# A change to a kernel

A Trainium2 kernel in Tile for eight cores. Each change is traced through the code before it is run; then its result is given, and at the end why.

## The inputs

From the reference program:

~~~python
D_MODEL = 1024
BATCH = 1
SEQ = 256
DEPTH = 2
HEAD_DIM = 64
N_HEADS_A = D_MODEL // (2 * HEAD_DIM)
N_HEADS_B = D_MODEL // (2 * HEAD_DIM)
N_KV_B = max(1, N_HEADS_B // 4)
GROUP_B = N_HEADS_B // N_KV_B
MIX_WIDTH = (N_HEADS_A + N_HEADS_B) * HEAD_DIM
DILATED_CONFIGS = ((128, 1), (512, 4), (2048, 16))
SWA_RADIUS = 128
N_BUCKETS = 32
MAX_DISTANCE = 1024
D_FF = ((8 * D_MODEL // 3 + 127) // 128) * 128
PLE_DIM = 256
EPS = 1e-6
QBLOCK = 128
NEG = -1e30
QKV_WIDTHS = (N_HEADS_A * HEAD_DIM, N_HEADS_A * HEAD_DIM, N_HEADS_A * HEAD_DIM,
              N_HEADS_B * HEAD_DIM, N_KV_B * HEAD_DIM, N_KV_B * HEAD_DIM)
QKV_WIDTH = sum(QKV_WIDTHS)
kernel_name = "hybrid_dilated_swa_macaron_encoder"
_drawn_inputs = setup_float32
def setup_float32(seed: int = 0) -> dict:
    key = jax.random.key(0)
    ks = jax.random.split(key, 20)
    f32 = jnp.float32
    def nrm(k, shape):
        return jax.random.normal(k, shape, f32)
    def w(k, shape, fan_in):
        return nrm(k, shape) * fan_in ** -0.5
    def gain(k, shape):
        return 1.0 + 0.05 * nrm(k, shape)
    return {
        "x": nrm(ks[0], (BATCH, SEQ, D_MODEL)),
        "p": nrm(ks[1], (DEPTH, BATCH, SEQ, PLE_DIM)),
        "rel_bias": 0.5 * nrm(ks[2], (N_BUCKETS, N_HEADS_A + N_HEADS_B)),
        "norm_ffn1": gain(ks[3], (DEPTH, D_MODEL)),
        "ffn1_w_in": w(ks[4], (DEPTH, D_MODEL, 2 * D_FF), D_MODEL),
        "ffn1_w_out": w(ks[5], (DEPTH, D_FF, D_MODEL), D_FF),
        "norm_mix": gain(ks[6], (DEPTH, D_MODEL)),
        "w_qkv": w(ks[7], (DEPTH, D_MODEL, QKV_WIDTH), D_MODEL),
        "q_norm_a": gain(ks[8], (DEPTH, HEAD_DIM)),
        "k_norm_a": gain(ks[9], (DEPTH, HEAD_DIM)),
        "q_norm_b": gain(ks[10], (DEPTH, HEAD_DIM)),
        "k_norm_b": gain(ks[11], (DEPTH, HEAD_DIM)),
        "sink_b": 0.5 * nrm(ks[12], (DEPTH, N_HEADS_B)),
        "w_o": w(ks[13], (DEPTH, MIX_WIDTH, D_MODEL), MIX_WIDTH),
        "norm_ffn2": gain(ks[14], (DEPTH, D_MODEL)),
        "ffn2_w_in": w(ks[15], (DEPTH, D_MODEL, 2 * D_FF), D_MODEL),
        "ffn2_w_out": w(ks[16], (DEPTH, D_FF, D_MODEL), D_FF),
        "norm_ple": gain(ks[17], (DEPTH, D_MODEL)),
        "w_ple_gate": w(ks[18], (DEPTH, D_MODEL, D_MODEL), D_MODEL),
        "w_ple_proj": w(ks[19], (DEPTH, PLE_DIM, D_MODEL), PLE_DIM),
    }
def setup_float32(seed=0):
    import zlib
    import numpy as np
    out = dict(_drawn_inputs(seed))
    spreads = {}
    factors = {'norm_mix': 3.77,
     'q_norm_a': 8.0,
     'k_norm_a': 8.0,
     'q_norm_b': 8.0,
     'k_norm_b': 8.0,
     'sink_b': 8.0,
     'norm_ple': 4.935}
    for name, (base, spread) in spreads.items():
        noise = np.random.default_rng([zlib.crc32(name.encode()), seed]).standard_normal(out[name].shape)
        drawn = base * np.exp(spread * noise) if base else spread * noise
        out[name] = __import__('jax').numpy.asarray(drawn.astype(out[name].dtype))
    for name, factor in factors.items():
        out[name] = (out[name] * factor).astype(out[name].dtype)
    return out
def setup_inputs():
    return {k: jnp.asarray(v).astype(jnp.bfloat16) for k, v in setup_float32(0).items()}
~~~

## The kernel

This version passes the check below.

~~~python
import math
import numpy as np
import concourse.bass as bass
import concourse.tile as tile
from concourse import mybir
F = mybir.ActivationFunctionType
A = mybir.AluOpType
AX = mybir.AxisListType
BF = mybir.dt.bfloat16
F32 = mybir.dt.float32
F16 = mybir.dt.float16
I32 = mybir.dt.int32
U16 = mybir.dt.uint16
P = 128
EPS = 1e-6
NEG = -1e30
LW = 136
FF = 352
GROUPS = [list(range(8))]
ALL = ("core_a", "core_b", "hbm")
def input_shard_spec():
    return {
        "ffn1_w_out": (None, ALL, None),
        "ffn2_w_out": (None, ALL, None),
        "w_o": (None, None, ALL),
        "w_ple_gate": (None, None, ALL),
        "w_ple_proj": (None, None, ALL),
    }
def _buckets():
    rel = np.arange(512) - 255
    n = np.abs(rel)
    nf = np.maximum(n, 1).astype(np.float32)
    large = 8 + (np.log(nf / np.float32(8)) / np.float32(math.log(128.0)) * np.float32(8)).astype(np.int32)
    large = np.minimum(large, 15)
    b = np.where(rel > 0, 16, 0) + np.where(n < 8, n, large)
    one = np.zeros((32, 512), np.float32)
    one[b, np.arange(512)] = 1.0
    return one
def _masks():
    i = np.arange(256)[:, None]
    j = np.arange(256)[None, :]
    d = np.abs(i - j)
    n = (d <= 64).astype(np.int32) + ((i - j) % 4 == 0) + ((i - j) % 16 == 0)
    a = np.where(n > 0, np.log(np.maximum(n, 1).astype(np.float64)), NEG)
    b = np.where(d <= 128, 0.0, NEG)
    m = np.stack([a, b], axis=1).astype(np.float32)
    return np.ascontiguousarray(m.reshape(2, 128, 2, 256).transpose(1, 0, 2, 3))
def kernel(tc, ins, outs):
    import contextlib
    import ml_dtypes
    nc = tc.nc
    V, S, T, G, SP = nc.vector, nc.scalar, nc.tensor, nc.gpsimd, nc.sync
    spid = SP.partition_id()
    vpid = V.partition_id()
    bf16 = ml_dtypes.bfloat16
    with contextlib.ExitStack() as es:
        cp = es.enter_context(tc.sbuf_pool(name="const", bufs=1))
        wp = es.enter_context(tc.sbuf_pool(name="weights", bufs=1))
        tp = es.enter_context(tc.sbuf_pool(name="temps", bufs=2))
        ps_gu = es.enter_context(tc.psum_pool(name="ps_gu", bufs=3))
        ps_fo = es.enter_context(tc.psum_pool(name="ps_fo", bufs=2))
        ps_tr = es.enter_context(tc.psum_pool(name="ps_tr", bufs=1))
        ps_sm = es.enter_context(tc.psum_pool(name="ps_sm", bufs=2))
        KINDS = ["a1", "hi", "lo", "ao", "x2", "a2", "xp", "xo"]
        every = {}
        for l in range(2):
            for kd in KINDS:
                dt = {"lo": U16}.get(kd, F16)
                if l == 1 and kd == "xo":
                    dt = BF
                for h in range(2):
                    every[l, kd, h] = cp.tile([P, 8, LW if kd == "lo" else P], dt, name=f"every_{kd}{l}{h}")
        slots = {key: i for i, key in enumerate(every)}
        cc = es.enter_context(
            tc.collective(replica_groups=GROUPS, shared_outs=[e[:] for e in every.values()], sems=len(every))
        )
        PACE = {
            (0, "a1", 0): 1, (0, "a1", 1): 1, (0, "mix", 0): 0, (0, "mix", 1): 17, (0, "ao", 0): 0, (0, "ao", 1): 0,
            (0, "x2", 0): 0, (0, "x2", 1): 8, (0, "a2", 0): 0, (0, "a2", 1): 1, (0, "xp", 0): 0, (0, "xp", 1): 1,
            (0, "xo", 0): 0, (0, "xo", 1): 7, (1, "a1", 0): 1, (1, "a1", 1): 1, (1, "mix", 0): 0, (1, "mix", 1): 15,
            (1, "ao", 0): 0, (1, "ao", 1): 0, (1, "a2", 0): 0, (1, "a2", 1): 0,
        }
        def exchange(key, src, **pattern):
            dst, sem = every[key], cc.sems[slots[key]]
            inc = cc.remote_dma_broadcast_einops(dst[:], src[:], remote_sem=sem, **pattern)
            cc.wait_inc(sem, inc, acquire=[dst[:]])
            return dst
        def gather(l, kd, h, msg):
            return exchange((l, kd, h), msg, repeat="R p f -> S p R f")
        def alltoall(l, kd, h, src):
            return exchange((l, kd, h), src, rearrange="R p S f -> S p R f")
        es.enter_context(tc.manual_schedule())
        pending = []
        SYNC = mybir.DependencyInfo(mybir.DependencyClass.Sync, mybir.DependencyReason.DATA)
        def later(out, src):
            pending.append((out, src))
        def pace(n, after=None):
            for _ in range(min(n, len(pending))):
                out, src = pending.pop(0)
                d = SP.dma_start(out=out, in_=src)
                if after is not None:
                    tc.add_manual_dep(d.ins, after.ins.name, SYNC, reason="pace the loads")
        W = {}
        def load_in(l, f):
            w = W["in", l, f] = wp.tile([P, 8, 2 * FF], BF, name=f"win{l}{f}", tag="win", bufs=3)
            src = ins[f"ffn{f}_w_in"][l].rearrange("(k p) c -> p k c", p=P)
            for g in range(2):
                for k in range(0, 8, 2):
                    later(
                        w[:, k : k + 2, g * FF : (g + 1) * FF],
                        src[:, k : k + 2, bass.ds(spid * FF + g * 2816, FF)],
                    )
        def load_out(l, f):
            w = W["out", l, f] = wp.tile([P, 3, 1024], BF, name=f"wout{l}{f}", tag="wout", bufs=3)
            src = ins[f"ffn{f}_w_out"][l]
            for k in range(3):
                n = min(P, FF - k * P)
                later(w[0:n, k, :], src[k * P : k * P + n, :])
        def load_qkv(l):
            w = W["qkv", l] = wp.tile([P, 8, 384], BF, name=f"wqkv{l}")
            src = ins["w_qkv"][l].rearrange("(k p) c -> p k c", p=P)
            kv = spid // 4
            for j, at in enumerate(
                [spid * 64, spid * 64 + 1536, spid * 64 + 512, kv * 64 + 2048, spid * 64 + 1024, kv * 64 + 2176]
            ):
                later(w[:, :, j * 64 : (j + 1) * 64], src[:, :, bass.ds(at, 64)])
        def load_o(l):
            w = W["o", l] = wp.tile([P, 8, P], BF, name=f"wo{l}")
            for a in range(2):
                later(
                    w[64 * a : 64 * (a + 1), :, :],
                    ins["w_o"][l, 512 * a : 512 * (a + 1)].rearrange("(k p) c -> p k c", p=64),
                )
        def load_gate(l):
            w = W["gate", l] = wp.tile([P, 8, P], BF, name=f"wgate{l}")
            src = ins["w_ple_gate"][l].rearrange("(k p) c -> p k c", p=P)
            for k in range(0, 8, 4):
                later(w[:, k : k + 4, :], src[:, k : k + 4, :])
        def load_pp(l):
            later(pr[:, l], ins["p"][l, 0].rearrange("(t p) c -> p t c", p=P))
            later(wproj[:, l], ins["w_ple_proj"][l].rearrange("(k p) c -> p k c", p=P))
        onehot_d = nc.inline_tensor(_buckets().astype(bf16), name="onehot_const")
        mask_d = nc.inline_tensor(_masks(), name="mask_const")
        ident_d = nc.inline_tensor(np.eye(128, dtype=np.float32).astype(bf16), name="ident_const")
        identf_d = nc.inline_tensor(np.eye(128, dtype=np.float32), name="identf_const")
        ident = cp.tile([P, P], BF, name="ident")
        nrm = cp.tile([64, P], BF, name="nrm")
        rel = cp.tile([32, 16], BF, name="rel")
        onehot = cp.tile([32, 512], BF, name="onehot")
        qg = cp.tile([P, 2], BF, name="qg")
        kg = cp.tile([P, 2], BF, name="kg")
        snk = cp.tile([P, 16], BF, name="snk")
        identf = cp.tile([P, P], F32, name="identf")
        pr = cp.tile([P, 2, 2, 256], BF, name="pr")
        wproj = cp.tile([P, 2, 2, P], BF, name="wproj")
        bias = cp.tile([P, 2, 2, 256], F32, name="bias")
        def load_norm(n, key):
            S.dma_start(
                out=nrm[16 * n : 16 * (n + 1), :], in_=ins[key][:, :].rearrange("l (k p) -> (l k) p", p=P)
            )
        xr = cp.tile([P, 2, 1024], BF, name="xr")
        SP.dma_start(out=xr[:, 0, :], in_=ins["x"][0, 0:P, :])
        S.dma_start(out=ident[:], in_=ident_d[:, :])
        for n, key in enumerate(["norm_ffn1", "norm_mix", "norm_ffn2", "norm_ple"]):
            load_norm(n, key)
        load_in(0, 1)
        pace(4)
        SP.dma_start(out=xr[:, 1, :], in_=ins["x"][0, P : 2 * P, :])
        pace(4)
        load_out(0, 1)
        pace(3)
        SP.dma_start(out=rel[:], in_=ins["rel_bias"][:, :])
        SP.dma_start(out=onehot[:], in_=onehot_d[:, :])
        load_qkv(0)
        pace(len(pending))
        SP.dma_start(out=identf[:], in_=identf_d[:, :])
        for t, nm in ((qg, "q_norm"), (kg, "k_norm")):
            for a, s in enumerate("ab"):
                SP.dma_start(out=t[64 * a : 64 * (a + 1), :], in_=ins[f"{nm}_{s}"][:, :].rearrange("l e -> e l"))
        SP.dma_start(out=snk[:], in_=ins["sink_b"][:, :].flatten().unsqueeze(0).broadcast_to([P, 16]))
        for t in range(2):
            later(bias[:, t], mask_d[:, t])
        load_o(0)
        load_in(0, 2)
        load_out(0, 2)
        load_gate(0)
        load_pp(0)
        load_in(1, 1)
        load_out(1, 1)
        load_qkv(1)
        load_o(1)
        load_in(1, 2)
        load_out(1, 2)
        load_gate(1)
        load_pp(1)
        ones = cp.tile([P, 1], BF, name="ones")
        V.memset(ones[:], 1.0)
        mhalf = cp.tile([P, 4], F32, name="mhalf")
        V.memset(mhalf[:], -0.5)
        qT = cp.tile([P, 2, 2, P], F32, name="qT")
        G.memset(qT[:], 0.0)
        kT = cp.tile([P, 2, P], F32, name="kT")
        ident16 = cp.tile([P, P], F16, name="ident16")
        V.tensor_copy(ident16[:], ident[:])
        gps = ps_tr.tile([P, 64], BF, name="gps", tag="tr")
        T.transpose(gps[:], nrm[:], ident[0:64, 0:64])
        gains = cp.tile([P, 64], F32, name="gains")
        V.tensor_copy(gains[:], gps[:])
        mygain = cp.tile([P, 2], F32, name="mygain")
        for l in range(2):
            V.tensor_copy(mygain[:, l : l + 1], gains[:, bass.ds(vpid + 16 + 8 * l, 1)])
        units = []
        def prescale_later(w, n, l, c0, c1):
            for k in range(8):
                units.append((w, k, 16 * n + 8 * l + k, c0, c1))
        def prescale(n):
            for _ in range(min(n, len(units))):
                w, k, c, c0, c1 = units.pop(0)
                V.tensor_scalar(
                    w[:, k, c0:c1].bitcast(F16), w[:, k, c0:c1], gains[:, c : c + 1], None, op0=A.mult
                )
        resid = [tp.tile([P, P], F32, name="resid", bufs=4) for h in range(2)]
        xT = [cp.tile([P, 8, P], BF, name=f"xT{h}") for h in range(2)]
        def load_x(h):
            for q in range(2):
                xps = ps_fo.tile([P, 4, P], BF, name="xps", tag="fo")
                for k in range(4):
                    c = 4 * q + k
                    T.transpose(xps[:, k, :], xr[:, h, c * P : (c + 1) * P], ident[:])
                if q == 0:
                    S.copy(xT[h][:, 0:4, :], xps[:])
                else:
                    V.tensor_copy(xT[h][:, 4:8, :], xps[:])
        def own_x(h):
            V.tensor_copy(resid[h][:], xT[h][:, bass.ds(vpid, 1), :].squeeze(1))
        def squares(xT):
            sq = tp.tile([P, 8, P], BF, name="sq")
            V.tensor_tensor(sq[:], xT[:], xT[:], op=A.mult)
            return sq
        def row_sums(sq):
            st = ps_sm.tile([P, 1], F32, name="st", tag="sm")
            for k in range(8):
                T.matmul(st[:], lhsT=sq[:, k, :], rhs=ones[:], start=(k == 0), stop=(k == 7))
            return st
        def half_rstd(st):
            v4 = tp.tile([P, 1], F32, name="v4")
            V.tensor_scalar(v4[:], st[:], 4.0 / 1024, 4 * EPS, op0=A.mult, op1=A.add)
            rh = tp.tile([P, 1], F32, name="rh")
            G.tensor_tensor(rh[:], v4[:], mhalf[:, 0:1], op=A.pow)
            return v4, rh
        def ffn_in(l, f, xT, before_gate=None, before_up=None):
            w = W["in", l, f]
            sq = squares(xT)
            g = ps_gu.tile([P, FF], F32, name="g", tag="gu")
            u = ps_gu.tile([P, FF], F32, name="u", tag="gu")
            def mm(c, o, ks):
                for k in ks:
                    T.matmul(
                        o[:], lhsT=xT[:, k, :], rhs=w[:, k, c * FF : (c + 1) * FF].bitcast(F16),
                        start=(k == 0), stop=(k == 7),
                    )
            if before_gate:
                before_gate()
            mm(0, g, range(6))
            st = row_sums(sq)
            mm(0, g, range(6, 8))
            v4, rh = half_rstd(st)
            rq = tp.tile([P, 1], F32, name="rq")
            V.reciprocal(rq[:], v4[:])
            th = tp.tile([P, FF], F32, name="th")
            S.activation(th[:], g[:], F.Tanh, scale=rh[:])
            if before_up:
                before_up()
            a = tp.tile([P, FF], F32, name="a")
            V.scalar_tensor_tensor(a[:], th[:], 1.0, g[:], op0=A.add, op1=A.mult)
            mm(1, u, range(8))
            act = tp.tile([P, FF], F16, name="act")
            V.scalar_tensor_tensor(act[:], a[:], rq[:], u[:], op0=A.mult, op1=A.mult)
            return act
        def ffn_out(l, f, act):
            wo = W["out", l, f]
            tps = ps_tr.tile([P, 3, P], F16, name="tps", tag="tr")
            for k in range(3):
                n = min(P, FF - k * P)
                T.transpose(tps[0:n, k, :], act[:, k * P : k * P + n], ident16[:])
            actT = tp.tile([P, 3, P], F16, name="actT")
            S.copy(actT[:, 0:2, :], tps[:, 0:2, :])
            V.tensor_copy(actT[0:96, 2, :], tps[0:96, 2, :])
            part = tp.tile([P, 8, P], F16, name="part")
            for q in range(2):
                fo = ps_fo.tile([P, 4, P], F32, name="fo", tag="fo")
                for m in range(4):
                    c = (4 * q + m) * P
                    for k in range(3):
                        n = min(P, FF - k * P)
                        T.matmul(
                            fo[:, m, :], lhsT=wo[0:n, k, c : c + P], rhs=actT[0:n, k, :], start=(k == 0), stop=(k == 2)
                        )
                if q == 0:
                    S.copy(part[:, 0:4, :], fo[:])
                else:
                    S.copy(part[:, 4:6, :], fo[:, 0:2, :])
                    last = V.tensor_copy(part[:, 6:8, :], fo[:, 2:4, :])
            return part, last
        def summed(parts):
            s = ps_sm.tile([P, P], F32, name="s", tag="sm")
            for r in range(8):
                T.matmul(s[:], lhsT=ident16[:], rhs=parts[:, r, :], start=(r == 0), stop=(r == 7))
            return s
        def new_resid(h, delta):
            new = tp.tile([P, P], F32, name="resid", bufs=4)
            V.tensor_tensor(new[:], delta[:], resid[h][:], op=A.add)
            resid[h] = new
            return new
        def update(l, kd, h, delta):
            msg = tp.tile([P, P], F16, name="msg", bufs=4)
            last = V.tensor_tensor(msg[:], delta[:], resid[h][:], op=A.add)
            out = gather(l, kd, h, msg)
            new_resid(h, delta)
            pace(PACE.get((l, kd, h), 0), last)
            return out
        def update_mix(l, h, delta):
            new = new_resid(h, delta)
            g = mygain[:, l : l + 1]
            sq = tp.tile([P, P], BF, name="sqo")
            S.activation(sq[:], new[:], F.Square)
            hi = tp.tile([P, P], F16, name="hi")
            V.tensor_scalar(hi[:], new[:], g, None, op0=A.mult)
            xh = gather(l, "hi", h, hi)
            lo = tp.tile([P, LW], U16, name="lo")
            nc.vector.memset(lo[:, P + 2 : LW], 0)
            V.scalar_tensor_tensor(lo[:, 0:P].bitcast(BF), new[:], g, hi[:], op0=A.mult, op1=A.subtract)
            st = ps_sm.tile([P, 1], F32, name="sto", tag="sm")
            T.matmul(st[:], lhsT=sq[:], rhs=ones[:], start=True, stop=True)
            last = S.copy(lo[:, P : P + 2].bitcast(F32), st[:])
            xl = gather(l, "lo", h, lo)
            pace(PACE[l, "mix", h], last)
            return xh, xl
        def qkv_in(l, h, xh, xl):
            w = W["qkv", l]
            o = ps_gu.tile([P, 384], F32, name="o", tag="gu")
            for k in range(7):
                T.matmul(o[:], lhsT=xh[:, k, :], rhs=w[:, k, :], start=(k == 0), stop=False)
            for k in range(8):
                T.matmul(o[:, 0:256], lhsT=xl[:, k, 0:P].bitcast(BF), rhs=w[:, k, 0:256], start=False, stop=False)
            T.matmul(o[:], lhsT=xh[:, 7, :], rhs=w[:, 7, :], start=False, stop=True)
            st = tp.tile([P, 1], F32, name="stm")
            V.tensor_reduce(st[:], xl[:, :, P : P + 2].bitcast(F32).rearrange("p r o -> p o r"), axis=AX.X, op=A.add)
            vx = tp.tile([P, 1], F32, name="vx")
            V.tensor_scalar(vx[:], st[:], 1.0 / 1024, EPS, op0=A.mult, op1=A.add)
            ve = tp.tile([P, 1], F32, name="ve")
            V.tensor_scalar(ve[:], vx[:], EPS, None, op0=A.mult)
            rx = tp.tile([P, 1], F32, name="rx")
            G.tensor_tensor(rx[:], vx[:], mhalf[:, 0:1], op=A.pow)
            sq4 = tp.tile([P, 4, 64], F32, name="sq4")
            S.activation(sq4[:], o[:, 0:256], F.Square)
            ss = tp.tile([P, 4], F32, name="ss")
            V.tensor_reduce(ss[:], sq4[:], axis=AX.X, op=A.add)
            v5 = tp.tile([P, 4], F32, name="v5")
            V.tensor_scalar(v5[:], ss[:], 1.0 / 64, ve[:], op0=A.mult, op1=A.add)
            rs = tp.tile([P, 4], F32, name="rs")
            G.tensor_tensor(rs[:], v5[:], mhalf[:], op=A.pow)
            S.activation(vv[:, h, :], o[:, 256:384], F.Copy, scale=rx[:])
            qk = tp.tile([P, 4, 64], F32, name="qk")
            V.tensor_tensor(
                qk[:],
                o[:, 0:256].rearrange("p (a e) -> p a e", a=4),
                rs[:].unsqueeze(2).broadcast_to([P, 4, 64]),
                op=A.mult,
            )
            return qk
        def qk_transpose(l, h, qk):
            tps = ps_tr.tile([P, 2, P], F32, name="qkt", tag="tr")
            for j in range(2):
                T.transpose(tps[:, j, :], qk[:, 2 * j : 2 * j + 2, :], identf[:])
            V.tensor_scalar(kT[:, h, :], tps[:, 1, :], kgf[:, l : l + 1], None, op0=A.mult)
            for a in range(2):
                r = slice(64 * a, 64 * (a + 1))
                S.activation(qT[r, h, a, :], tps[r, 0, :], F.Copy, scale=qgf[r, l : l + 1])
        def scores(h):
            s = ps_gu.tile([P, 2, 256], F32, name="s", tag="gu")
            for a in range(2):
                T.matmul(s[:, a, :], lhsT=qT[:, h, a, :], rhs=kT[:], start=True, stop=True)
            return s
        def softmax(l, h, s):
            lg = tp.tile([P, 2, 256], F32, name="lg")
            m = tp.tile([P, 2], F32, name="m")
            nm = tp.tile([P, 2], F32, name="nm")
            p = tp.tile([P, 2, 256], F16, name="p")
            den = tp.tile([P, 2], F32, name="den")
            for a in range(2):
                V.tensor_tensor_reduce(
                    out=lg[:, a, :], in0=s[:, a, :], in1=bias[:, h, a, :], scale=1.0, scalar=NEG,
                    op0=A.add, op1=A.max, accum_out=m[:, a : a + 1],
                )
            V.tensor_scalar(nm[:, 0:1], m[:, 0:1], -1.0, None, op0=A.mult)
            V.tensor_scalar(nm[:, 1:2], m[:, 1:2], snkf[:, l : l + 1], -1.0, op0=A.max, op1=A.mult)
            for a in range(2):
                S.activation(
                    p[:, a, :], lg[:, a, :], F.Exp, bias=nm[:, a : a + 1], accum_out=den[:, a : a + 1]
                )
            es_ = tp.tile([P, 1], F32, name="es")
            S.activation(es_[:], nm[:, 1:2], F.Exp, bias=snkf[:, l : l + 1])
            return p, den, es_
        def normalize(p, den, es_):
            V.tensor_tensor(den[:, 1:2], den[:, 1:2], es_[:], op=A.add)
            rd = tp.tile([P, 2], F32, name="rd")
            V.reciprocal(rd[:], den[:])
            dg = tp.tile([P, 2, P], F16, name="dg")
            for a in range(2):
                V.tensor_scalar(dg[:, a, :], ident16[:], rd[:, a : a + 1], None, op0=A.mult)
            return dg
        def attend(l, h, p, dg):
            tps = ps_fo.tile([P, 2, 2, P], F32, name="pt", tag="fo")
            pT = tp.tile([P, 2, 2, P], F16, name="pT")
            for kt in range(2):
                for a in range(2):
                    T.matmul(
                        tps[:, kt, a, :], lhsT=p[:, a, kt * P : (kt + 1) * P], rhs=dg[:, a, :], start=True, stop=True
                    )
            S.copy(pT[:, 0], tps[:, 0])
            V.tensor_copy(pT[:, 1], tps[:, 1])
            o = ps_sm.tile([P, 2, P], F32, name="oT", tag="sm")
            for kt in range(2):
                T.matmul(o[:], lhsT=vv[:, kt, :], rhs=pT[:, kt], start=(kt == 0), stop=(kt == 1))
            msg = tp.tile([P, P], F16, name="msg", bufs=4)
            S.copy(msg[64:128, :], o[64:128, 1, :])
            last = V.tensor_copy(msg[0:64, :], o[0:64, 0, :])
            out = gather(l, "ao", h, msg)
            pace(PACE[l, "ao", h], last)
            return out
        def proj(l, oT):
            w = W["o", l]
            s = ps_sm.tile([P, P], F32, name="wo", tag="sm")
            for r in range(8):
                T.matmul(s[:], lhsT=w[:, r, :], rhs=oT[:, r, :], start=(r == 0), stop=(r == 7))
            return s
        def ple_gate(l, xT):
            w = W["gate", l]
            sq = squares(xT)
            st = row_sums(sq)
            gt = ps_sm.tile([P, P], F32, name="gt", tag="sm")
            for k in range(8):
                T.matmul(gt[:], lhsT=xT[:, k, :], rhs=w[:, k, :].bitcast(F16), start=(k == 0), stop=(k == 7))
            v4, rh = half_rstd(st)
            th = tp.tile([P, P], F32, name="pth")
            S.activation(th[:], gt[:], F.Tanh, scale=rh[:])
            return th
        qgf = cp.tile([P, 2], F32, name="qgf")
        kgf = cp.tile([P, 2], F32, name="kgf")
        snkf = cp.tile([P, 2], F32, name="snkf")
        pph = [[cp.tile([P, P], F32, name=f"pph{l}{h}") for h in range(2)] for l in range(2)]
        tbs = []
        def make_tables():
            V.tensor_scalar(qgf[:], qg[:], 0.125, None, op0=A.mult)
            V.tensor_copy(kgf[:], kg[:])
            for l in range(2):
                V.tensor_copy(snkf[:, l : l + 1], snk[:, bass.ds(vpid + 8 * l, 1)])
            scr = nc.dram_tensor("bias_scratch", [2, P, 512], BF)
            for a in range(2):
                tab = tp.tile([32, P], BF, name="tab")
                V.tensor_copy(tab[:], rel[:, bass.ds(vpid + 8 * a, 1)].broadcast_to([32, P]))
                gp = ps_gu.tile([P, 512], F32, name="gp", tag="gu")
                T.matmul(gp[:], lhsT=tab[:], rhs=onehot[:], start=True, stop=True)
                gs = tp.tile([P, 512], BF, name="gs")
                S.copy(gs[:], gp[:])
                SP.dma_start(out=scr[a], in_=gs[:])
            for a in range(2):
                tb = tp.tile([P, 2, 256], BF, name="tb")
                for t in range(2):
                    src = scr[a]
                    skew = bass.AP(src.tensor, a * P * 512 + 255 - 128 * t, [[511, P], [1, 256]])
                    SP.dma_start(out=tb[:, t, :], in_=skew)
                tbs.append(tb)
        def make_bias():
            for a in range(2):
                V.tensor_tensor(bias[:, :, a, :], bias[:, :, a, :], tbs[a][:], op=A.add)
        def make_pp(l):
            pT = tp.tile([P, 2, 256], BF, name="plT", bufs=1)
            tps = ps_tr.tile([P, 2, 256], BF, name="ptp", tag="tr")
            for k in range(2):
                for t in range(2):
                    T.transpose(tps[:, k, t * P : (t + 1) * P], pr[:, l, t, k * P : (k + 1) * P], ident[:])
            S.copy(pT[:], tps[:])
            for t in range(2):
                o = ps_sm.tile([P, P], F32, name="ppo", tag="sm")
                for k in range(2):
                    T.matmul(
                        o[:], lhsT=pT[:, k, t * P : (t + 1) * P], rhs=wproj[:, l, k, :], start=(k == 0), stop=(k == 1)
                    )
                V.tensor_scalar(pph[l][t][:], o[:], 0.5, None, op0=A.mult)
        H = range(2)
        w = W["in", 0, 1]
        prescale_later(w, 0, 0, 0, FF)
        prescale_later(w, 0, 0, FF, 2 * FF)
        def ready_x1():
            load_x(1)
            prescale(8)
        load_x(0)
        cur = xT
        for l in range(2):
            vv = cp.tile([P, 2, P], F16, name=f"vv{l}")
            if l == 0:
                acts = [ffn_in(l, 1, cur[0], before_gate=lambda: prescale(8), before_up=ready_x1)]
                own_x(0)
                acts.append(ffn_in(l, 1, cur[1]))
                own_x(1)
            else:
                prescale(len(units))
                acts = [ffn_in(l, 1, cur[h]) for h in H]
            parts = []
            for h in H:
                part, last = ffn_out(l, 1, acts[h])
                parts.append(alltoall(l, "a1", h, part))
                pace(PACE[l, "a1", h], last)
            if l == 0:
                make_tables()
            xs = [update_mix(l, h, summed(parts[h])) for h in H]
            if l == 0:
                make_bias()
            qk = [qkv_in(l, h, *xs[h]) for h in H]
            for h in H:
                qk_transpose(l, h, qk[h])
            prescale_later(W["in", l, 2], 2, l, 0, 2 * FF)
            sc = [scores(h) for h in H]
            prescale(2)
            sm = [softmax(l, h, sc[h]) for h in H]
            oT = []
            for h in H:
                dg = normalize(*sm[h])
                oT.append(attend(l, h, sm[h][0], dg))
            prescale(4)
            cur = []
            for h in H:
                cur.append(update(l, "x2", h, proj(l, oT[h])))
            prescale(len(units))
            acts = [ffn_in(l, 2, cur[h]) for h in H]
            parts = []
            for h in H:
                part, last = ffn_out(l, 2, acts[h])
                parts.append(alltoall(l, "a2", h, part))
                pace(PACE[l, "a2", h], last)
            prescale_later(W["gate", l], 3, l, 0, P)
            prescale(8)
            make_pp(l)
            cur = [update(l, "xp", h, summed(parts[h])) for h in H]
            if l == 0:
                prescale_later(W["in", 1, 1], 0, 1, 0, 2 * FF)
                prescale(3)
                ths = [ple_gate(l, cur[h]) for h in H]
                cur = []
                for h in H:
                    dl = tp.tile([P, P], F16, name="dl")
                    V.scalar_tensor_tensor(dl[:], ths[h][:], 1.0, pph[l][h][:], op0=A.add, op1=A.mult)
                    dT = ps_sm.tile([P, P], F32, name="dT", tag="sm")
                    T.matmul(dT[:], lhsT=dl[:], rhs=ident16[:], start=True, stop=True)
                    cur.append(update(l, "xo", h, dT))
            else:
                base = []
                for h in H:
                    xrow = ps_tr.tile([P, P], F32, name="xrow", tag="tr")
                    T.transpose(xrow[:], resid[h][:], identf[:])
                    b = tp.tile([P, P], F32, name="base")
                    V.tensor_tensor(b[:], xrow[:], pph[l][h][:], op=A.add)
                    base.append(b)
                ths = [ple_gate(l, cur[h]) for h in H]
                for h in H:
                    dl = tp.tile([P, P], F32, name="dlf")
                    V.tensor_tensor(dl[:], ths[h][:], pph[l][h][:], op=A.mult)
                    msg = tp.tile([P, P], BF, name="msgo")
                    V.tensor_tensor(msg[:], dl[:], base[h][:], op=A.add)
                    full = gather(l, "xo", h, msg)
                    SP.dma_start(
                        out=outs[0][0, h * P : (h + 1) * P, :], in_=full[:].rearrange("p r f -> p (r f)")
                    )
        assert not pending and not units
~~~

## The check

Each version is built for the chip and then run in the instruction-level simulator with its race detector on. The run must end, and the outputs must be finite and agree with the reference within bounds. A version can fail by a data race, a semaphore race, a deadlock, NaN or inf, wrong values, a read of memory that it has not written, or a refusal by the build. The simulator fills memory that was never written with NaN and refuses most reads of bytes that still belong to an earlier tile. Tile gives a tile its slot at its first write; tiles of one tag take their slots in the order in which the code first writes them, while other ready work may be reordered; a deadlock over slots is found when the kernel is built. The race detector takes semaphore waits and drains, with what follows from them, as order. Queue order serves between TensorE's matmuls and transposes, except in the row-tile case below; on another engine it does not order a compute instruction's write after an earlier compute instruction's read, whatever the distance. It also counts as data races, when nothing orders them, two engines on one PSUM bank and 32-partition quadrant, reads included; two matmuls from different row tiles of one tiling mode into one bank and quadrant; and two Pool instructions in which different Q7 cores both read or both write the same 16 partitions, the cores being counted from each operand's start partition. A wait on an engine's compute instruction covers its earlier compute instructions. Most reads of SBUF or PSUM bytes last written under another tensor's name are refused, padding included.

## Change 1, to the kernel above

~~~diff
--- before.py
+++ after.py
@@ -15,6 +15,7 @@
 EPS = 1e-6
 NEG = -1e30
 LW = 136
+WARM = 256
 FF = 352
 GROUPS = [list(range(8))]
 ALL = ("core_a", "core_b", "hbm")
@@ -61,6 +62,7 @@
         ps_fo = es.enter_context(tc.psum_pool(name="ps_fo", bufs=2))
         ps_tr = es.enter_context(tc.psum_pool(name="ps_tr", bufs=1))
         ps_sm = es.enter_context(tc.psum_pool(name="ps_sm", bufs=2))
+        ps_warm = es.enter_context(tc.psum_pool(name="ps_warm", bufs=1))
         KINDS = ["a1", "hi", "lo", "ao", "x2", "a2", "xp", "xo"]
         every = {}
         for l in range(2):
@@ -80,6 +82,7 @@
             (0, "xo", 0): 0, (0, "xo", 1): 7, (1, "a1", 0): 1, (1, "a1", 1): 1, (1, "mix", 0): 0, (1, "mix", 1): 15,
             (1, "ao", 0): 0, (1, "ao", 1): 0, (1, "a2", 0): 0, (1, "a2", 1): 0,
         }
+        WARMUP = {"start": 0, "a1": 0, "mix": 0, "norm": 0, "soft": 0, "ao": 0, "x2": 0, "a2": 0, "xp": 0, "xo": 0}
         def exchange(key, src, **pattern):
             dst, sem = every[key], cc.sems[slots[key]]
             inc = cc.remote_dma_broadcast_einops(dst[:], src[:], remote_sem=sem, **pattern)
@@ -195,6 +198,12 @@
         load_pp(1)
         ones = cp.tile([P, 1], BF, name="ones")
         V.memset(ones[:], 1.0)
+        idle = cp.tile([P, P + WARM], BF, name="idle")
+        V.memset(idle[:], 0.0)
+        idle_ps = ps_warm.tile([P, WARM], F32, name="idle_ps")
+        def warm(n):
+            for _ in range(n):
+                T.matmul(idle_ps[:], lhsT=idle[:, 0:P], rhs=idle[:, P:], start=True, stop=True)
         mhalf = cp.tile([P, 4], F32, name="mhalf")
         V.memset(mhalf[:], -0.5)
         qT = cp.tile([P, 2, 2, P], F32, name="qT")
@@ -202,6 +211,7 @@
         kT = cp.tile([P, 2, P], F32, name="kT")
         ident16 = cp.tile([P, P], F16, name="ident16")
         V.tensor_copy(ident16[:], ident[:])
+        warm(WARMUP["start"])
         gps = ps_tr.tile([P, 64], BF, name="gps", tag="tr")
         T.transpose(gps[:], nrm[:], ident[0:64, 0:64])
         gains = cp.tile([P, 64], F32, name="gains")
@@ -213,26 +223,39 @@
         def prescale_later(w, n, l, c0, c1):
             for k in range(8):
                 units.append((w, k, 16 * n + 8 * l + k, c0, c1))
-        def prescale(n):
+        def prescale(n, eng=V):
             for _ in range(min(n, len(units))):
                 w, k, c, c0, c1 = units.pop(0)
-                V.tensor_scalar(
-                    w[:, k, c0:c1].bitcast(F16), w[:, k, c0:c1], gains[:, c : c + 1], None, op0=A.mult
-                )
+                out, in_, g = w[:, k, c0:c1].bitcast(F16), w[:, k, c0:c1], gains[:, c : c + 1]
+                if eng is V:
+                    V.tensor_scalar(out, in_, g, None, op0=A.mult)
+                else:
+                    S.activation(out, in_, F.Copy, scale=g)
         resid = [tp.tile([P, P], F32, name="resid", bufs=4) for h in range(2)]
-        xT = [cp.tile([P, 8, P], BF, name=f"xT{h}") for h in range(2)]
+        xT = [cp.tile([P, 8, P], F16, name=f"xT{h}") for h in range(2)]
         def load_x(h):
             for q in range(2):
                 xps = ps_fo.tile([P, 4, P], BF, name="xps", tag="fo")
                 for k in range(4):
                     c = 4 * q + k
                     T.transpose(xps[:, k, :], xr[:, h, c * P : (c + 1) * P], ident[:])
-                if q == 0:
-                    S.copy(xT[h][:, 0:4, :], xps[:])
-                else:
-                    V.tensor_copy(xT[h][:, 4:8, :], xps[:])
+                for k in range(4):
+                    c = 4 * q + k
+                    if c in (2, 5, 7):
+                        S.activation(xT[h][:, c, :], xps[:, k, :], F.Copy, scale=gains[:, c : c + 1])
+                    else:
+                        V.tensor_scalar(xT[h][:, c, :], xps[:, k, :], gains[:, c : c + 1], None, op0=A.mult)
+        def x_squares(h):
+            st = cp.tile([P, 1], F32, name=f"stx{h}")
+            junk = tp.tile([P, 1024], BF, name="junk", bufs=1)
+            S.activation(junk[:], xr[:, h, :], F.Square, accum_out=st[:])
+            return st
         def own_x(h):
-            V.tensor_copy(resid[h][:], xT[h][:, bass.ds(vpid, 1), :].squeeze(1))
+            own = tp.tile([P, P], BF, name="own")
+            V.tensor_copy(own[:], xr[:, h, bass.ds(vpid * P, P)])
+            ops = ps_tr.tile([P, P], BF, name="ops", tag="tr")
+            T.transpose(ops[:], own[:], ident[:])
+            V.tensor_copy(resid[h][:], ops[:])
         def squares(xT):
             sq = tp.tile([P, 8, P], BF, name="sq")
             V.tensor_tensor(sq[:], xT[:], xT[:], op=A.mult)
@@ -248,21 +271,22 @@
             rh = tp.tile([P, 1], F32, name="rh")
             G.tensor_tensor(rh[:], v4[:], mhalf[:, 0:1], op=A.pow)
             return v4, rh
-        def ffn_in(l, f, xT, before_gate=None, before_up=None):
+        def ffn_in(l, f, xT, st=None, before_up=None):
             w = W["in", l, f]
-            sq = squares(xT)
+            sq = squares(xT) if st is None else None
+            def cast(ap):
+                return ap if sq is None else ap.bitcast(F16)
             g = ps_gu.tile([P, FF], F32, name="g", tag="gu")
             u = ps_gu.tile([P, FF], F32, name="u", tag="gu")
             def mm(c, o, ks):
                 for k in ks:
                     T.matmul(
-                        o[:], lhsT=xT[:, k, :], rhs=w[:, k, c * FF : (c + 1) * FF].bitcast(F16),
+                        o[:], lhsT=xT[:, k, :], rhs=cast(w[:, k, c * FF : (c + 1) * FF]),
                         start=(k == 0), stop=(k == 7),
                     )
-            if before_gate:
-                before_gate()
             mm(0, g, range(6))
-            st = row_sums(sq)
+            if sq is not None:
+                st = row_sums(sq)
             mm(0, g, range(6, 8))
             v4, rh = half_rstd(st)
             rq = tp.tile([P, 1], F32, name="rq")
@@ -383,34 +407,29 @@
                 T.matmul(s[:, a, :], lhsT=qT[:, h, a, :], rhs=kT[:], start=True, stop=True)
             return s
         def softmax(l, h, s):
-            lg = tp.tile([P, 2, 256], F32, name="lg")
-            m = tp.tile([P, 2], F32, name="m")
-            nm = tp.tile([P, 2], F32, name="nm")
-            p = tp.tile([P, 2, 256], F16, name="p")
+            lg, m = lgs[h], tp.tile([P, 2], F32, name="m")
+            V.tensor_copy(lg[:, 1, 256:257], snkf[:, l : l + 1])
+            p = tp.tile([P, 2, 257], F16, name="p")
             den = tp.tile([P, 2], F32, name="den")
             for a in range(2):
                 V.tensor_tensor_reduce(
-                    out=lg[:, a, :], in0=s[:, a, :], in1=bias[:, h, a, :], scale=1.0, scalar=NEG,
-                    op0=A.add, op1=A.max, accum_out=m[:, a : a + 1],
+                    out=lg[:, a, 0:256], in0=s[:, a, :], in1=bias[:, h, a, :], scale=-1.0,
+                    scalar=snkf[:, l : l + 1] if a else -NEG,
+                    op0=A.add, op1=A.min, accum_out=m[:, a : a + 1],
                 )
-            V.tensor_scalar(nm[:, 0:1], m[:, 0:1], -1.0, None, op0=A.mult)
-            V.tensor_scalar(nm[:, 1:2], m[:, 1:2], snkf[:, l : l + 1], -1.0, op0=A.max, op1=A.mult)
-            for a in range(2):
                 S.activation(
-                    p[:, a, :], lg[:, a, :], F.Exp, bias=nm[:, a : a + 1], accum_out=den[:, a : a + 1]
+                    p[:, a, 0 : 256 + a], lg[:, a, 0 : 256 + a], F.Exp, bias=m[:, a : a + 1], scale=-1.0,
+                    accum_out=den[:, a : a + 1],
                 )
-            es_ = tp.tile([P, 1], F32, name="es")
-            S.activation(es_[:], nm[:, 1:2], F.Exp, bias=snkf[:, l : l + 1])
-            return p, den, es_
-        def normalize(p, den, es_):
-            V.tensor_tensor(den[:, 1:2], den[:, 1:2], es_[:], op=A.add)
+            return p, den
+        def normalize(p, den):
             rd = tp.tile([P, 2], F32, name="rd")
             V.reciprocal(rd[:], den[:])
             dg = tp.tile([P, 2, P], F16, name="dg")
             for a in range(2):
                 V.tensor_scalar(dg[:, a, :], ident16[:], rd[:, a : a + 1], None, op0=A.mult)
             return dg
-        def attend(l, h, p, dg):
+        def attend_transpose(p, dg):
             tps = ps_fo.tile([P, 2, 2, P], F32, name="pt", tag="fo")
             pT = tp.tile([P, 2, 2, P], F16, name="pT")
             for kt in range(2):
@@ -420,6 +439,8 @@
                     )
             S.copy(pT[:, 0], tps[:, 0])
             V.tensor_copy(pT[:, 1], tps[:, 1])
+            return pT
+        def attend(l, h, pT):
             o = ps_sm.tile([P, 2, P], F32, name="oT", tag="sm")
             for kt in range(2):
                 T.matmul(o[:], lhsT=vv[:, kt, :], rhs=pT[:, kt], start=(kt == 0), stop=(kt == 1))
@@ -449,13 +470,10 @@
         qgf = cp.tile([P, 2], F32, name="qgf")
         kgf = cp.tile([P, 2], F32, name="kgf")
         snkf = cp.tile([P, 2], F32, name="snkf")
+        lgs = [cp.tile([P, 2, 257], F32, name=f"lg{h}") for h in range(2)]
         pph = [[cp.tile([P, P], F32, name=f"pph{l}{h}") for h in range(2)] for l in range(2)]
         tbs = []
         def make_tables():
-            V.tensor_scalar(qgf[:], qg[:], 0.125, None, op0=A.mult)
-            V.tensor_copy(kgf[:], kg[:])
-            for l in range(2):
-                V.tensor_copy(snkf[:, l : l + 1], snk[:, bass.ds(vpid + 8 * l, 1)])
             scr = nc.dram_tensor("bias_scratch", [2, P, 512], BF)
             for a in range(2):
                 tab = tp.tile([32, P], BF, name="tab")
@@ -472,9 +490,14 @@
                     skew = bass.AP(src.tensor, a * P * 512 + 255 - 128 * t, [[511, P], [1, 256]])
                     SP.dma_start(out=tb[:, t, :], in_=skew)
                 tbs.append(tb)
+        def make_gains():
+            V.tensor_scalar(qgf[:], qg[:], 0.125, None, op0=A.mult)
+            V.tensor_copy(kgf[:], kg[:])
+            for l in range(2):
+                V.tensor_scalar(snkf[:, l : l + 1], snk[:, bass.ds(vpid + 8 * l, 1)], -1.0, None, op0=A.mult)
         def make_bias():
             for a in range(2):
-                V.tensor_tensor(bias[:, :, a, :], bias[:, :, a, :], tbs[a][:], op=A.add)
+                G.tensor_tensor(bias[:, :, a, :], bias[:, :, a, :], tbs[a][:], op=A.add)
         def make_pp(l):
             pT = tp.tile([P, 2, 256], BF, name="plT", bufs=1)
             tps = ps_tr.tile([P, 2, 256], BF, name="ptp", tag="tr")
@@ -490,21 +513,16 @@
                     )
                 V.tensor_scalar(pph[l][t][:], o[:], 0.5, None, op0=A.mult)
         H = range(2)
-        w = W["in", 0, 1]
-        prescale_later(w, 0, 0, 0, FF)
-        prescale_later(w, 0, 0, FF, 2 * FF)
-        def ready_x1():
-            load_x(1)
-            prescale(8)
-        load_x(0)
         cur = xT
         for l in range(2):
             vv = cp.tile([P, 2, P], F16, name=f"vv{l}")
             if l == 0:
-                acts = [ffn_in(l, 1, cur[0], before_gate=lambda: prescale(8), before_up=ready_x1)]
-                own_x(0)
-                acts.append(ffn_in(l, 1, cur[1]))
-                own_x(1)
+                load_x(0)
+                acts = [ffn_in(l, 1, xT[0], st=x_squares(0), before_up=lambda: load_x(1))]
+                acts.append(ffn_in(l, 1, xT[1], st=x_squares(1)))
+                make_tables()
+                for h in H:
+                    own_x(h)
             else:
                 prescale(len(units))
                 acts = [ffn_in(l, 1, cur[h]) for h in H]
@@ -513,37 +531,44 @@
                 part, last = ffn_out(l, 1, acts[h])
                 parts.append(alltoall(l, "a1", h, part))
                 pace(PACE[l, "a1", h], last)
+            warm(WARMUP["a1"])
+            xs = [update_mix(l, h, summed(parts[h])) for h in H]
+            warm(WARMUP["mix"])
             if l == 0:
-                make_tables()
-            xs = [update_mix(l, h, summed(parts[h])) for h in H]
+                make_gains()
+            qk = [qkv_in(l, h, *xs[h]) for h in H]
             if l == 0:
                 make_bias()
-            qk = [qkv_in(l, h, *xs[h]) for h in H]
+            warm(WARMUP["norm"])
             for h in H:
                 qk_transpose(l, h, qk[h])
             prescale_later(W["in", l, 2], 2, l, 0, 2 * FF)
             sc = [scores(h) for h in H]
-            prescale(2)
+            prescale(4)
+            prescale(3, S)
             sm = [softmax(l, h, sc[h]) for h in H]
-            oT = []
-            for h in H:
-                dg = normalize(*sm[h])
-                oT.append(attend(l, h, sm[h][0], dg))
-            prescale(4)
+            warm(WARMUP["soft"])
+            dg = [normalize(*sm[h]) for h in H]
+            pT = [attend_transpose(sm[h][0], dg[h]) for h in H]
+            oT = [attend(l, h, pT[h]) for h in H]
+            prescale(1)
+            prescale_later(W["gate", l], 3, l, 0, P)
+            prescale(8, S)
+            warm(WARMUP["ao"])
             cur = []
             for h in H:
                 cur.append(update(l, "x2", h, proj(l, oT[h])))
-            prescale(len(units))
+            warm(WARMUP["x2"])
             acts = [ffn_in(l, 2, cur[h]) for h in H]
             parts = []
             for h in H:
                 part, last = ffn_out(l, 2, acts[h])
                 parts.append(alltoall(l, "a2", h, part))
                 pace(PACE[l, "a2", h], last)
-            prescale_later(W["gate", l], 3, l, 0, P)
-            prescale(8)
             make_pp(l)
+            warm(WARMUP["a2"])
             cur = [update(l, "xp", h, summed(parts[h])) for h in H]
+            warm(WARMUP["xp"])
             if l == 0:
                 prescale_later(W["in", 1, 1], 0, 1, 0, 2 * FF)
                 prescale(3)
@@ -555,6 +580,7 @@
                     dT = ps_sm.tile([P, P], F32, name="dT", tag="sm")
                     T.matmul(dT[:], lhsT=dl[:], rhs=ident16[:], start=True, stop=True)
                     cur.append(update(l, "xo", h, dT))
+                warm(WARMUP["xo"])
             else:
                 base = []
                 for h in H:
~~~

### Trace

1. The hunks in order.
 - `WARM = 256`: a constant.
 - `ps_warm`: a PSUM pool, one buffer.
 - `WARMUP`: ten zeros.
 - `idle` (SBUF, 768 bytes), `idle_ps` (PSUM, 1 KiB, padded to a bank), `warm(n)`.
 - `prescale` gains an engine argument.
 - `xT` becomes F16 and gain-scaled; `x_squares` and a new `own_x` use `junk`, `stx*`, `own`, `ops`.
 - `ffn_in` takes `st` and drops `before_gate`.
 - Softmax works on negated logits in `lgs[h]` with a 257th column; `attend` is split.
 - `make_gains` leaves `make_tables`; `make_bias` moves to Pool.
 - The main loop is reordered.

2. PSUM banks. `ps_gu` has only tag "gu" with 3 buffers, `ps_fo` "fo" with 2, `ps_tr` "tr" with 1 (`ops` included), `ps_sm` "sm" with 2. That is 8 of 8 banks, and `idle_ps` would be a ninth. Is it ever given one? `warm` runs `for _ in range(n)`, every call passes a `WARMUP` value, and all ten are 0. No instruction writes or reads `idle_ps`. A slot comes at the first write, and there is none. Whether opening the pool or declaring the tile reserves space regardless is not shown by the printed lines. On the stated slot rule the demand stays at 8; this remains the main doubt.

3. SBUF, in bytes per partition with 32-byte padding.
 - `every`: 2 × (7 × 4096 + 4352) = 66048.
 - Weights: 33792 + 18432 + 12288 + 4096 + 4096 = 72704.
 - Constants, including `idle` 768, the two `lgs` 4160, and `stx*` 64: 29376.
 - Temps, including `junk` 2048, `own` 512 and `p` 2112, with the old `lg`, `nm` and `es` gone: 43840.
 - The sum is 211968. The Trainium skill gives about 208 KiB usable on trn2 after the descriptor scratch, about 212,800 bytes. About 800 bytes remain, so it fits, narrowly.

4. First FFN. `load_x` scales chunk c by `gains[:, c : c + 1]`; the removed prescale used column 16·0 + 8·0 + k = k, the same column. `xT` partitions are features, so a per-partition scale is right. `gains` is written before `load_x(0)` is called. Chunks 2, 5 and 7 go to the scalar engine and the rest to the vector engine; both read one bank of `xps`, and Tile serializes two engines on a bank of one tensor.

5. `x_squares` sums squares of raw `xr[:, h, :]` along the row, giving [P, 1] with sequence on partitions, the shape `row_sums` gave. Mean square of ungained x is what the norm needs. In `ffn_in`, `sq` is None, so `cast` leaves the weights bf16, and nothing has prescaled W["in", 0, 1]. F16 by bf16 operands are not new: `qkv_in` multiplies F16 `xh` by bf16 `w`. The values agree.

6. `own_x`: `xr[:, h, bass.ds(vpid * P, P)]` at core 0 covers columns 0 to 127, and at core 7 columns 896 to 1023, in bounds. The transpose gives features on partitions, as the old `xT` slice did, unscaled as the residual must be. `resid[0]` then `resid[1]` are first written here, before `update_mix` reads them.

7. Are weights loaded before each moved prescale? The late list has 53 loads: bias 2, o 2, in(0,2) 8, out 3, gate 2, pp 2, making 19, then 34 for layer 1. Layer 0 pops 1 + 1 + 17 = 19 by the end of mix, so W["in", 0, 2] and W["gate", 0] are written in the code before `prescale(4)` and `prescale(8, S)`. x2 pops 8, reaching 27, which covers W["in", 1, 1]. Then 28, 29, 36; layer 1 pops 2 and 15, reaching 53. Gate 1 is in by then.

8. Unit counts. W["in", l, 2] queues 8; 4 + 3 + 1 takes them all before `ffn_in(l, 2)`. The gate queues 8 and `prescale(8, S)` empties it. W["in", 1, 1] queues 8, with 3 taken and the rest by `prescale(len(units))` in layer 1. The final assertion holds. `F.Copy` with a [P, 1] scale is a form already used for `vv`.

9. Softmax. `snkf` now holds minus the sink, written by `make_gains` before `qkv_in`. With `scale=-1.0` applied to the sum, lg = −(s + bias), and min from 1e30 or −sink gives m = −max. Exp of −lg + m is the logit minus max; column 256 gives exp(sink − max), so `den` for head 1 already holds the sink term. Masked entries become 1e30 and exp gives 0. `lg[:, 0, 256]` is never written, but head 0 reads `0 : 256`; head 1 reads 257, the last from `V.tensor_copy(lg[:, 1, 256:257], ...)`.
 Is a tensor-valued `scalar` legal? It is an fp32 [P, 1] SBUF operand starting at partition 0, a form the skill describes for the vector engine; this builder's signature is not printed. `p[:, 1, :]` starts at byte 514, a multiple of 2, so it is element-aligned.

10. Slots in the split attention: two `dg`, two `pT`, two `pt` in "fo" with 2 buffers, two `p`, two `den`. Each tag has two slots and first writes follow code order, so no cycle forms. `junk` with one slot is reused only by the scalar engine, and Tile orders that reuse.

11. `make_bias` on Pool: `bias`, `tbs` and the output are all SBUF, all starting at partition 0. The bias loads come at the two a1 paces and the table loads in `make_tables`, both earlier. Each core keeps its own 16 partitions, and the vector engine's later read is a tracked dependency. `make_tables` before `ffn_out` takes "gu" after both FFN halves' tiles, whose readers precede it.

12. Weighing: values, load order, units and slots close. The riskiest newcomer is the ninth PSUM tile; `WARMUP` being all zero leaves it without a first write, so it should take no bank. A refusal by the build is the next likeliest result, from a reservation at declaration or from SBUF's narrow margin. The forecast is a pass.

Verdict before the run: it passes the check (chance of passing: 66 in 100).

### Result

The version was refused by the build.

~~~text
ValueError: Not enough space for pool "ps_warm" with 2 kb per partition, max_allocated=0 in MemoryType.PSUM. There was 0 banks left
Pool allocated at kernel.py:81
~~~

## Trying a fix

Steps 2 and 12 named this fault as the doubt and then weighed it wrongly. With "gu" 3, "fo" 2, "tr" 1 and "sm" 2 holding 8 banks, `ps_warm` asks for a ninth of 2 kb and finds 0 left, although max_allocated=0 and every `WARMUP` count is 0. The output has to share an existing tag.

~~~diff
--- before.py
+++ after.py
@@ -63,5 +63,4 @@
         ps_tr = es.enter_context(tc.psum_pool(name="ps_tr", bufs=1))
         ps_sm = es.enter_context(tc.psum_pool(name="ps_sm", bufs=2))
-        ps_warm = es.enter_context(tc.psum_pool(name="ps_warm", bufs=1))
         KINDS = ["a1", "hi", "lo", "ao", "x2", "a2", "xp", "xo"]
         every = {}
@@ -201,7 +200,7 @@
         idle = cp.tile([P, P + WARM], BF, name="idle")
         V.memset(idle[:], 0.0)
-        idle_ps = ps_warm.tile([P, WARM], F32, name="idle_ps")
         def warm(n):
             for _ in range(n):
+                idle_ps = ps_gu.tile([P, WARM], F32, name="idle_ps", tag="gu")
                 T.matmul(idle_ps[:], lhsT=idle[:, 0:P], rhs=idle[:, P:], start=True, stop=True)
         mhalf = cp.tile([P, 4], F32, name="mhalf")
~~~

The four remaining pools need exactly 8 banks. The warm matmuls keep their switch, and their 1 KiB output fits a "gu" slot; with all counts 0 no such tile is even declared. What may have been hidden is an SBUF refusal, since 211968 of about 212,800 bytes are claimed, or a refusal of the tensor `scalar` in `tensor_tensor_reduce`. The moved loads, units and slots recount correctly, so a pass is the likelier result. Chance of passing: 80 in 100.

The patched version passed the check.

The pass confirms that four pools fit and that neither suspect in the forecast refused the build; the patched version was not run on a chip. The patch cures the fault and gives up the separate warm bank: with a count above 0, each warm tile would take a "gu" slot in turn, which no run tested. "The output has to share an existing tag" is too strong: unused columns of a tile already counted would also add no bank.

## Why change 1 failed

A PSUM pool is charged, for each tag of its declared tiles (none here uses `offset=`), `bufs` times the largest tile of that tag, padded to whole banks. The refusal shows that this holds even for a tile that no instruction writes: it charges 2 kb for the 1 KiB `idle_ps`. The Trainium skill's page on PSUM gives 8 banks per partition. Before the change the four pools filled them exactly, and every PSUM tile drew on one of their tags.

On a chip. The build refuses this version, so no program exists and nothing reaches a chip.

The trace in hindsight. Step 2 went wrong. It counted "8 of 8 banks, and `idle_ps` would be a ninth", then let it go: "A slot comes at the first write, and there is none." That rule says when a tile receives one of its pool's slots; it was taken, unchecked, to mean that an unwritten tile costs its pool no space. Step 2's remark that the printed lines do not settle a reservation should have weighed toward refusal.

Step 12 repeated the error as "it should take no bank", though it ranked a refusal next.

Recounted, step 3's terms hold: 66048 + 72704 + 29376 + 43840 = 211968, about 800 below the about 212,800 usable. The patched version keeps the same SBUF tiles and builds, so that second suspect was no fault. Steps 7 and 8 also recount correctly.

To carry over. When a change adds a PSUM pool or tag, add up, over all pools open at the same time and their declared tags without `offset=`, `bufs` times the banks of the tag's largest tile, hold the sum against 8, and count a tile that no instruction ever writes.
